# Later placement of the last residual block's split, squares and norm statistics within the first feed-forward unit of each layer, on ScalarE and VectorE

A Trainium2 kernel in raw Bass, reviewed for correctness before it was run.

## The reference

~~~python
import jax, jax.numpy as jnp
from jax import lax
import numpy as np
D_MODEL = 2048
BATCH = 1
SEQ = 256
DEPTH = 2
CHUNK = 64
HEAD_DIM = 64
N_Q_HEADS = 16
N_KV_HEADS = 2
GQA_GROUP = N_Q_HEADS // N_KV_HEADS
ATTN_WIDTH = N_Q_HEADS * HEAD_DIM
KV_WIDTH = N_KV_HEADS * HEAD_DIM
WINDOW = 128
WINDOW_CHUNKS = WINDOW // CHUNK
CONV_CH = D_MODEL - ATTN_WIDTH
CONV_WIDTH = 31
SHORT_CONV_WIDTH = 3
SHORT_CONV_CH = D_MODEL
EVEN_IN = 2 * CONV_CH + ATTN_WIDTH + 2 * KV_WIDTH
ODD_IN = 3 * SHORT_CONV_CH
D_FF = -(-8 * D_MODEL // (3 * 256)) * 256
N_EVEN = (DEPTH + 1) // 2
N_ODD = DEPTH // 2
RMS_EPS = 1e-6
LN_EPS = 1e-5
MASK_VALUE = -1e30
kernel_name = 'hybrid_conformer_swa_shortconv_encoder'
def rms_norm(x, g):
    x32 = x.astype(jnp.float32)
    y = x32 * lax.rsqrt(jnp.mean(x32 * x32, axis=-1, keepdims=True) + RMS_EPS)
    return (y * g.astype(jnp.float32)).astype(x.dtype)
def layer_norm(x, g, b):
    x32 = x.astype(jnp.float32)
    mu = jnp.mean(x32, axis=-1, keepdims=True)
    xc = x32 - mu
    var = jnp.mean(xc * xc, axis=-1, keepdims=True)
    y = xc * lax.rsqrt(var + LN_EPS) * g.astype(jnp.float32) + b.astype(jnp.float32)
    return y.astype(x.dtype)
def causal_depthwise_conv(x, w):
    k, c = w.shape
    return lax.conv_general_dilated(
        x, w[:, None, :].astype(x.dtype), window_strides=(1,), padding=[(k - 1, 0)],
        dimension_numbers=('NWC', 'WIO', 'NWC'), feature_group_count=c)
def alibi_slopes():
    return jnp.exp2(-8.0 * jnp.arange(1, N_Q_HEADS + 1, dtype=jnp.float32) / N_Q_HEADS)
def banded_sink_attention(q, k, v, sinks):
    b, t = q.shape[0], q.shape[1]
    nc = t // CHUNK
    pad = WINDOW - CHUNK
    qc = q.reshape(b, nc, CHUNK, N_KV_HEADS, GQA_GROUP, HEAD_DIM)
    kp = jnp.pad(k, ((0, 0), (pad, 0), (0, 0), (0, 0))).reshape(b, nc + WINDOW_CHUNKS - 1, CHUNK, N_KV_HEADS, HEAD_DIM)
    vp = jnp.pad(v, ((0, 0), (pad, 0), (0, 0), (0, 0))).reshape(b, nc + WINDOW_CHUNKS - 1, CHUNK, N_KV_HEADS, HEAD_DIM)
    kb = jnp.concatenate([kp[:, i:i + nc] for i in range(WINDOW_CHUNKS)], axis=2)
    vb = jnp.concatenate([vp[:, i:i + nc] for i in range(WINDOW_CHUNKS)], axis=2)
    scale = HEAD_DIM ** -0.5
    scores = jnp.einsum('bcqkgd,bcskd->bckgqs', qc, kb).astype(jnp.float32) * scale
    dist = jnp.abs(pad + jnp.arange(CHUNK)[:, None] - jnp.arange(WINDOW)[None, :]).astype(jnp.float32)
    alibi = (-alibi_slopes()[:, None, None] * dist[None]).reshape(N_KV_HEADS, GQA_GROUP, CHUNK, WINDOW)
    key_pos = jnp.arange(nc)[:, None] * CHUNK - pad + jnp.arange(WINDOW)[None, :]
    valid = (key_pos >= 0)[None, :, None, None, None, :]
    scores = jnp.where(valid, scores + alibi, MASK_VALUE)
    sink = sinks.astype(jnp.float32).reshape(N_KV_HEADS, GQA_GROUP)[None, None, :, :, None, None]
    sink_col = jnp.broadcast_to(sink, scores.shape[:-1] + (1,))
    probs = jax.nn.softmax(jnp.concatenate([scores, sink_col], axis=-1), axis=-1)[..., :-1]
    out = jnp.einsum('bckgqs,bcskd->bcqkgd', probs.astype(v.dtype), vb)
    return out.reshape(b, t, ATTN_WIDTH)
def conv_attention_mixer(h, w_in, w_out, dw_w, dw_b, ln_g, ln_b, qn_g, kn_g, sinks):
    b, t, _ = h.shape
    z = h @ w_in
    s1 = CONV_CH
    s2 = 2 * CONV_CH
    s3 = s2 + ATTN_WIDTH
    s4 = s3 + KV_WIDTH
    a, gate, q, k, v = jnp.split(z, [s1, s2, s3, s4], axis=-1)
    u = a * jax.nn.sigmoid(gate)
    u = causal_depthwise_conv(u, dw_w) + dw_b
    u = jax.nn.silu(layer_norm(u, ln_g, ln_b))
    q = rms_norm(q.reshape(b, t, N_Q_HEADS, HEAD_DIM), qn_g)
    k = rms_norm(k.reshape(b, t, N_KV_HEADS, HEAD_DIM), kn_g)
    v = v.reshape(b, t, N_KV_HEADS, HEAD_DIM)
    o = banded_sink_attention(q, k, v, sinks)
    return jnp.concatenate([u, o], axis=-1) @ w_out
def short_conv_mixer(h, w_in, conv_w, w_out):
    bg, cg, u = jnp.split(h @ w_in, 3, axis=-1)
    y = bg * causal_depthwise_conv(cg * u, conv_w)
    return y @ w_out
def swiglu_ffn(h, w_gate, w_up, w_down):
    return (jax.nn.silu(h @ w_gate) * (h @ w_up)) @ w_down
def setup_inputs(seed: int = 0) -> dict:
    key = jax.random.key(seed)
    ks = jax.random.split(key, 20)
    f32 = jnp.float32
    res_scale = (2.0 * DEPTH) ** -0.5
    def nrm(k, shape, s):
        return jax.random.normal(k, shape, f32) * s
    return {
        'x': jax.random.normal(ks[0], (BATCH, SEQ, D_MODEL), f32),
        'mix_norm_g': 1.0 + nrm(ks[1], (DEPTH, D_MODEL), 0.02),
        'ffn_norm_g': 1.0 + nrm(ks[2], (DEPTH, D_MODEL), 0.02),
        'hy_w_in': nrm(ks[3], (N_EVEN, D_MODEL, EVEN_IN), D_MODEL ** -0.5),
        'hy_w_out': nrm(ks[4], (N_EVEN, D_MODEL, D_MODEL), D_MODEL ** -0.5 * res_scale),
        'conv_dw_w': nrm(ks[5], (N_EVEN, CONV_WIDTH, CONV_CH), CONV_WIDTH ** -0.5),
        'conv_dw_b': nrm(ks[6], (N_EVEN, CONV_CH), 0.02),
        'conv_ln_g': 1.0 + nrm(ks[7], (N_EVEN, CONV_CH), 0.02),
        'conv_ln_b': nrm(ks[8], (N_EVEN, CONV_CH), 0.02),
        'q_norm_g': 1.0 + nrm(ks[9], (N_EVEN, HEAD_DIM), 0.02),
        'k_norm_g': 1.0 + nrm(ks[10], (N_EVEN, HEAD_DIM), 0.02),
        'attn_sinks': nrm(ks[11], (N_EVEN, N_Q_HEADS), 1.0),
        'sc_w_in': nrm(ks[12], (N_ODD, D_MODEL, ODD_IN), D_MODEL ** -0.5),
        'sc_conv_w': nrm(ks[13], (N_ODD, SHORT_CONV_WIDTH, SHORT_CONV_CH), SHORT_CONV_WIDTH ** -0.5),
        'sc_w_out': nrm(ks[14], (N_ODD, SHORT_CONV_CH, D_MODEL), SHORT_CONV_CH ** -0.5 * res_scale),
        'ffn_w_gate': nrm(ks[15], (DEPTH, D_MODEL, D_FF), D_MODEL ** -0.5),
        'ffn_w_up': nrm(ks[16], (DEPTH, D_MODEL, D_FF), D_MODEL ** -0.5),
        'ffn_w_down': nrm(ks[17], (DEPTH, D_FF, D_MODEL), D_FF ** -0.5 * res_scale),
    }
def reference(x, mix_norm_g, ffn_norm_g, hy_w_in, hy_w_out, conv_dw_w, conv_dw_b, conv_ln_g,
              conv_ln_b, q_norm_g, k_norm_g, attn_sinks, sc_w_in, sc_conv_w, sc_w_out,
              ffn_w_gate, ffn_w_up, ffn_w_down):
    for layer in range(DEPTH):
        h = rms_norm(x, mix_norm_g[layer])
        i = layer // 2
        if layer % 2 == 0:
            x = x + conv_attention_mixer(h, hy_w_in[i], hy_w_out[i], conv_dw_w[i], conv_dw_b[i],
                                         conv_ln_g[i], conv_ln_b[i], q_norm_g[i], k_norm_g[i],
                                         attn_sinks[i])
        else:
            x = x + short_conv_mixer(h, sc_w_in[i], sc_conv_w[i], sc_w_out[i])
        h = rms_norm(x, ffn_norm_g[layer])
        x = x + swiglu_ffn(h, ffn_w_gate[layer], ffn_w_up[layer], ffn_w_down[layer])
    return x
_drawn_inputs = setup_inputs
def setup_inputs(seed=0):
    import zlib
    import numpy as np
    out = dict(_drawn_inputs(seed))
    spreads = {}
    factors = {'mix_norm_g': 3.378,
     'ffn_norm_g': 4.727,
     'conv_dw_b': 4.867,
     'conv_ln_g': 8.0,
     'conv_ln_b': 8.0,
     'q_norm_g': 8.0,
     'k_norm_g': 8.0,
     'attn_sinks': 3.106}
    for name, (base, spread) in spreads.items():
        noise = np.random.default_rng([zlib.crc32(name.encode()), seed]).standard_normal(out[name].shape)
        drawn = base * np.exp(spread * noise) if base else spread * noise
        out[name] = __import__('jax').numpy.asarray(drawn.astype(out[name].dtype))
    for name, factor in factors.items():
        out[name] = (out[name] * factor).astype(out[name].dtype)
    return out
~~~

## The kernel before

This version passed the check below.

Parts that the change does not touch are left out, as marked.

~~~python
from contextlib import ExitStack
import concourse.bass as bass
from concourse import mybir
F32 = mybir.dt.float32
F32R = mybir.dt.float32r
ALU = mybir.AluOpType
ACT = mybir.ActivationFunctionType
AX_X = mybir.AxisListType.X
P = 128
NB = 512
RING = 4
SLOT_K = 2
HB = NB // 2
HALF_K = 2 * SLOT_K
PRODUCTS = 8
SK = 3
UNIT_OPS = 17
PRODUCT_PLACES = {0: 0, 1: 1, 3: 0, 5: 3, 6: 0, 9: 2, 12: 3}
MADE = {3: 1, 6: 2, 9: 3, 12: 4}
REST_K = ((3, 7), (8, 9), (10, 11), (12, 13), (14, 15))
CHUNKS = ((0, 3), (3, 7), (7, 11))
RMS_EPS = 1e-6
LN_EPS = 1e-5
def ds(start, size):
    return bass.ds(start, size)
class Plan:
# ... lines 27 to 46 left out
    def unit(self, name):
        self.units[name] = (len(self.units), self.slots, list(self.pair_uses))
        for i in range(UNIT_OPS):
            self.operand(i not in PRODUCT_PLACES, False)
        self.pair_uses = [uses + 1 for uses in self.pair_uses]
    def job(self, name, pair, k_tiles, adds=False, slot_k=SLOT_K):
# ... lines 53 to 68 left out
def encoder_kernel(nc, x_in, w_in, w_out, sc_in, sc_out, w_gate, w_up, w_down, cols_in, tables_in, out):
    SEQ, D = x_in.shape
    FF = w_gate.shape[2]
    DEPTH = w_gate.shape[0]
    TT = SEQ // P
    KD = D // P
    KF = FF // P
    NJ = D // NB
    NF = FF // NB
    BK = NB // P
    HD, HQ, HKV = 64, 16, 2
    GQ = HQ // HKV
    AW = HQ * HD
    CC = D - AW
    KC = CC // P
    TAPS = 31
    PAD = TAPS - 1
    KVW = HKV * HD
    assert TT == 2 and DEPTH == 2 and KVW == P and 2 * KVW == HB and CC == 2 * NB and AW == 2 * NB
    SD = KD // SLOT_K
    SN = KD // HALF_K
    SH = SD // 2
    KY = max(u1 - u0 for u0, u1 in CHUNKS) * BK
    assert CHUNKS[-1][1] == NF and KD == 16 and SK == 3
    MIXG, FFNG = 0, DEPTH * KD
    DWW = FFNG + DEPTH * KD
    DWB = DWW + KC * TAPS
    LNG = DWB + KC
    LNB = LNG + KC
    SCW = LNB + KC
    QG = SCW + 3 * KD
    KG = QG + HD
    SINK = KG + HD
    NCOLS = SINK + HQ
# ... lines 103 to 116 left out
    OUT_ORDER = ((0, 0), (0, 1), (1, 0), (1, 1), (0, 2), (1, 2), (0, 3), (1, 3))
    for g, nb in OUT_ORDER:
        plan.job(("attn_out", g, nb), nb % 2, KC // 2, adds=(g == 1))
    P_GROUPS = (2, 4, 2, 4)
    P_BEFORE = (0, 2, 6, 8)
# ... lines 122 to 143 left out
    OUT_PAIRS = (0, 1, 2, 0)
# ... lines 145 to 191 left out
    JOB, GROUP, HIGH, LOW, SLOTS = plan.jobs, plan.groups, plan.highs, plan.lows, plan.slots
    UNIT_BASE = [o0 for _, o0, _ in plan.units.values()]
    UNIT_OF = {o0 + i: o0 for _, o0, _ in plan.units.values() for i in range(UNIT_OPS)}
    UNIT, LOAD, ON_POOL, LOW_COUNT = plan.units, plan.load_of, plan.on_pool, plan.low_count
    with ExitStack() as ctx:
        def sb(name, shape, dt=F32, stack=ctx):
            return stack.enter_context(nc.sbuf_tensor(name, shape, dt))
        def sem(name):
            return ctx.enter_context(nc.semaphore(name))
# ... lines 201 to 255 left out
        with ExitStack() as late:
            late.enter_context(nc.sbuf_tensor("s_raw_too", [P, 4, SK, NB], F32))
            late.enter_context(nc.sbuf_tensor("xS_too", [P, 2, SK, SK, P], F32))
# ... lines 259 to 269 left out
        LATE_JOBS = [(name, h) for h in range(2) for name in ("g1", "a1")]
        SHARE = 24
# ... lines 272 to 279 left out
        ALL_TAPS = len(dve_taps)
        acc_place = {2: 0, 3: 1, 5: 0, 6: 1, 7: 0}
        FIRST_TAP, SECOND_TAPS = JOB["kv"][0] + 5, JOB[("g1", 0)][0] + 13
# ... lines 283 to 287 left out
        def pool_adds(n):
            return sum(not starts_sum(*step) for step in pool_taps[:n + 1])
        banks = [ctx.enter_context(nc.psum_tensor(f"pair{p}", [P, TT, NB], F32)) for p in range(3)]
        pairs = [[banks[p][:, t, :] for t in range(TT)] for p in range(3)]
        tbank = [ctx.enter_context(nc.psum_tensor(f"tbank{b}", [P, NB], F32)) for b in range(2)]
# ... lines 293 to 458 left out
        def _(pool):
# ... lines 460 to 464 left out
            def add_taps(a, b):
                for n in range(a, min(b, len(pool_taps))):
# ... lines 467 to 469 left out
                    pool.wait_ge(product_ready, n + 1)
                    if not starts_sum(c, k - 1):
                        pool.wait_ge(pool_tap_done, pool_adds(pool_taps.index((c, k - 1))))
                    nc.gpsimd.tensor_tensor(cv[:, c, :], products[:, n % PRODUCTS, :], cv[:, c, :],
# ... lines 474 to 482 left out
        def _(pe):
            def slots(job, q0, q1, hi, lo, k0=0, last=None, adds=False):
                s0, pair, uses = JOB[job]
                last = q1 if last is None else last
                if q0 == 0 and not adds and uses:
                    pe.wait_ge(pair_read[pair], uses)
                for q in range(q0, q1):
# ... lines 490 to 492 left out
                    for kk in range(SLOT_K):
                        k = k0 + SLOT_K * q + kk
                        first, end = (q == 0 and kk == 0 and not adds), (q == last - 1 and kk == SLOT_K - 1)
                        for t in range(TT):
                            o = pairs[pair][t][:, :]
# ... lines 498 to 570 left out
            def x_transposes(norm, b):
                for t in range(TT):
                    transposes(("x", norm, b, t),
                               [xs[:, t, b * NB + k * P:b * NB + (k + 1) * P] for k in range(BK)])
            def x_split(norm, b):
                pe.wait_ge(lo_ready, LOW[("x", norm, b, TT - 1)] + 1)
            def read_out(job):
# ... lines 578 to 636 left out
            for b in range(NJ):
                x_split(0, b)
                slots("g0", 2 * b, 2 * b + 2, x_hi, x_lo, last=SD)
                if b + 2 < NJ:
# ... lines 641 to 754 left out
            def unit(layer, i, before=None, norm=None, last_out=None):
# ... lines 756 to 758 left out
                c = pairs[1][0][:, :]
                if norm is not None:
                    pe.wait_ge(lo_ready, LOW[("x", norm, 0, 0)] + 1)
                pe.wait_ge(pair_read[2], uses[2])
                product(o, a, xT_hi[:, 0:SK, tok(0)], xT_lo[:, 0:SK, tok(0)], True)
                if norm is not None:
                    pe.wait_ge(lo_ready, LOW[("s4", norm)] + 1)
                pe.wait_ge(pair_read[1], uses[1])
                product(o + 1, c, xS_hi[:, 2, :, :], xS_lo[:, 2, :, :], True, False)
                rest(o + 2, 0, 1, (False, True))
                if norm is not None:
                    read_out(last_out)
                    x_transposes(norm, NJ - 1)
                product(o + 3, e, xT_hi[:, 0:SK, tok(1)], xT_lo[:, 0:SK, tok(1)], True)
                if norm is not None:
                    x_split(norm, 2)
                rest(o + 4, 1, 1, (False, False))
                if before is not None:
                    y_transposes(layer, before)
                pe.wait_ge(pair_read[0], uses[0])
# ... lines 779 to 785 left out
                rest(o + 10, 1, 0, (False, False))
                if norm is not None:
                    x_split(norm, 3)
                rest(o + 11, 3, 1, (False, False))
                product(o + 12, a2, xT_hi[:, 4:4 + SK, tok(1)], xT_lo[:, 4:4 + SK, tok(1)], False, False)
# ... lines 791 to 794 left out
            def down(layer, ch, norm_after=None):
# ... lines 796 to 806 left out
                slots(("end", layer, ch, 1), 0, 2, y_hi, y_lo, k0=SLOT_K * (n - 2), adds=True)
                if norm_after is None:
                    slots(d[2], 0, n, y_hi, y_lo)
                    slots(d[3], 0, n, y_hi, y_lo)
# ... lines 811 to 832 left out
            for b in range(2):
                x_split(2, b)
                slots(("cg", 0), 2 * b, 2 * b + 2, x_hi, x_lo, last=SD)
            read_out(("down", 0, len(CHUNKS) - 1, NJ - 1))
            x_transposes(2, NJ - 1)
            x_split(2, 2)
            slots(("cg", 0), 4, 6, x_hi, x_lo, last=SD)
            x_split(2, 3)
            slots(("cg", 0), 6, SD, x_hi, x_lo)
            for j in range(NJ):
# ... lines 843 to 869 left out
        def _(act):
# ... lines 871 to 909 left out
            def sums_highs_second(norm):
                x_highs(norm, 1)
                sum_high(norm, 2, xT_hi[:, 0:SK, tok(1)], raw0[:, 1, 0:SK, :])
                sum_high(norm, 3, xS_hi[:, 0, :, :], raw0[:, 0, 0:SK, :])
                sum_high(norm, 4, xS_hi[:, 2, :, :], sums[:, 1, 0:SK, :])
            def x_highs(norm, b):
                for t in range(TT):
                    high_of_scaled(("x", norm, b, t), xT_hi, slice(BK * b, BK * (b + 1)), t)
# ... lines 918 to 921 left out
            def copy_group(name, dest):
# ... lines 923 to 927 left out
                nc.scalar.activation(dest, src, ACT.Copy).then_inc(t_read[b], 1)
            def x_squares(b):
                for t in range(TT):
                    link(nc.scalar.activation(junk[:, :], xs[:, t, blk(b)], ACT.Square,
# ... lines 932 to 951 left out
            for b in range(NJ):
                x_highs(0, b)
                highs(max(2 * b, 1), 2 * b + 2)
                x_squares(b)
            norm_root(0)
            def read_by_other(job):
# ... lines 958 to 1031 left out
            highs_and_taps(q10 + 3, q10 + 5)
            root_of(1)
            highs_and_taps(q10 + 5, q10 + 8)
            query_copies(0)
            highs_and_taps(q10 + 8, z0 + 3)
            exps(0)
            read_pair("q1", ACT.Copy, q_tok[:, :, NB:2 * NB])
            query_squares(1)
            highs_and_taps(z0 + 3, z0 + 5)
            exps(1)
            prob_copies(0, 0, 2)
            highs_and_taps(z0 + 5, z0 + 6)
            root_of(2)
            highs_and_taps(z0 + 6, z0 + 7)
            read_by_other("a0")
            read_narrow(("g1", 0), ACT.Sigmoid, gated[:, :, 0:HB])
            highs_and_taps(z0 + 7, z0 + 8)
            prob_copies(1, 0, 2)
            highs_and_taps(z0 + 8, z0 + 9)
            prob_copies(1, 2, 4)
            highs_and_taps(z0 + 9, z0 + 10)
            query_copies(1)
            highs_and_taps(z0 + 10, z0 + 12)
            heads_highs(0)
            highs_and_taps(z0 + 12, z0 + 13)
            u1_copy(0)
            exps(2)
            highs_and_taps(z0 + 13, z0 + 15)
            exps(3)
            prob_copies(2, 0, 2)
            highs_and_taps(z0 + 15, z0 + 17)
            read_narrow(("g1", 1), ACT.Sigmoid, gated[:, :, HB:NB])
            highs_and_taps(z0 + 17, z0 + 18)
            prob_copies(3, 0, 2)
            highs_and_taps(z0 + 18, ao0 + 3)
            prob_copies(3, 2, 4)
            highs_and_taps(ao0 + 3, ao0 + 4)
            u1_copy(1)
            highs_and_taps(ao0 + 4, ao0 + 6)
            heads_highs(1)
            highs_and_taps(ao0 + 6, ao0 + 17)
            s0 = co0
            act.wait_ge(meansq_ready, 1)
            nc.scalar.activation(idle[:, :], meansq[:, :], ACT.Sqrt).then_inc(act_step, 1)
            for q in range(KC // 2):
                act.wait_ge(cv_centered, q + 1)
                nc.scalar.activation(ln_sq[:, 2 * q:2 * q + 2, :], cv[:, 2 * q:2 * q + 2, :],
                                     ACT.Square).then_inc(ln_sq_ready, 1)
            highs(ao0 + 17, ao0 + 19)
            act.wait_ge(ln_v_ready, 1)
            nc.scalar.activation(ln_r[:, :], ln_v[:, :], ACT.Sqrt).then_inc(ln_root_ready, 1)
            steps[0] += 1
            act.wait_ge(act_step, steps[0])
            link(nc.scalar.activation(idle[:, :], meansq[:, :], ACT.Silu))
            highs(ao0 + 19, ao0 + 20)
            for q in range(KC // 2):
                act.wait_ge(ln_scaled, q + 1)
                for c in range(2 * q, 2 * q + 2):
                    ins = nc.scalar.activation(cv[:, c, :], cv[:, c, :], ACT.Silu,
                                               bias=col(LNB + c), scale=col(LNG + c))
                ins.then_inc(silu_done, 1)
                act.wait_ge(silu_done, q + 1)
                nc.scalar.activation(uT_hi[:, 2 * q:2 * q + 2, :], cv[:, 2 * q:2 * q + 2, :],
                                     ACT.Copy).then_inc(hi_ready, 1)
            at = s0 + 4
            for nb in range(1, NJ):
                after = s0 + SH * nb + 2
                highs(at, after + 3)
                at = after + 3
                if nb == 1:
                    sums_highs_first(1)
                elif nb == 2:
                    sums_highs_second(1)
                else:
                    x_highs(1, nb - 1)
                x_squares(nb - 1)
            def silus(layer, i):
                n, o, uses = UNIT[(layer, i)]
                act.wait_ge(pair_read[0], uses[0] + 1)
                if n:
                    act.wait_ge(mixed_ready, n)
                for t in range(TT):
                    ins = nc.scalar.activation(gated[:, t, :], snap[:, t, :], ACT.Silu, scale=rstd[:, t:t + 1])
                ins.then_inc(gated_ready, 1)
            def snapshot(n, o):
                act.wait_ge(w_used, o + 1)
                if n:
                    act.wait_ge(gated_ready, n)
                nc.scalar.activation(snap[:, 0, :], pairs[2][0][:, :], ACT.Copy).then_inc(snapped, 1)
            def y_highs(layer, i):
                k = BK * (i - [u0 for u0, u1 in CHUNKS if u0 <= i][-1])
                for t in range(TT):
                    high_of_group(("y", layer, i, t), yT_hi, slice(k, k + BK), t)
            def unit(layer, i, at, before=None, norm=None):
                n, o, _ = UNIT[(layer, i)]
                highs(at, o + 4)
                if before is not None:
                    silus(layer, before)
                snapshot(n, o)
                highs(o + 4, o + 7)
                if norm is not None:
                    x_highs(norm, NJ - 1)
                    x_squares(NJ - 1)
                highs(o + 7, o + 8)
                if before is not None:
                    y_highs(layer, before)
                highs(o + 8, o + 9)
                if norm is not None:
                    norm_root(norm)
                highs(o + 9, o + 10)
                highs(o + 10, o + 13)
                highs(o + 13, o + 17)
                if norm is not None:
                    act.wait_ge(rstd_ready, norm + 1)
                return o + 17
            def down(layer, ch, at, norm_after=None):
                u0, u1 = CHUNKS[ch]
                n = chunk_slots(ch)
                d = [JOB[("down", layer, ch, nb)][0] for nb in range(NJ)]
                highs(at, d[0] + 4)
                silus(layer, u1 - 1)
                highs(d[0] + 4, d[1] + 4)
                y_highs(layer, u1 - 1)
                if norm_after is None:
                    end = d[3] + n
                    highs(d[1] + 4, end)
                    return end
                highs(d[1] + 4, d[2] + 5)
                x_highs(norm_after, 0)
                x_squares(0)
                highs(d[2] + 5, d[2] + 8)
                x_highs(norm_after, 1)
                x_squares(1)
                highs(d[2] + 8, d[3] + 7)
                x_highs(norm_after, 2)
                x_squares(2)
                return d[3] + 7
            def ffn(layer, norm, at, norm_after):
                for ch, (u0, u1) in enumerate(CHUNKS):
                    at = unit(layer, u0, at, None, norm if u0 == 0 else None)
                    for i in range(u0 + 1, u1):
                        at = unit(layer, i, at, i - 1)
                    at = down(layer, ch, at, norm_after if u1 == NF else None)
                return at
            at = ffn(0, 1, at, 2)
            def mixer_block(j):
                s0 = JOB[("cg", j)][0]
                if j:
                    act.wait_ge(pair_read[1], JOB[("cu", j)][2])
                read_pair(("cg", j), ACT.Copy, gated)
                highs(s0 + SD + 3, s0 + 2 * SD + 7)
                if j:
                    act.wait_ge(c3_done, 3 * BK * j)
                for t in range(TT):
                    n, b, _ = GROUP[("c", j, t)]
                    act.wait_ge(t_ready, n + 1)
                    nc.scalar.activation(cT[:, :, 2 + t * P:2 + (t + 1) * P], bank4(b),
                                         ACT.Copy).then_inc(t_read[b], 1)
                highs(s0 + 2 * SD + 7, s0 + 3 * SD + 3)
                pair = JOB[("bg", j)][1]
                act.wait_ge(w_used, s0 + 3 * SD)
                for t in range(TT):
                    ins = nc.scalar.activation(bg_tok[:, t, :], pairs[pair][t][:, :], ACT.Copy,
                                               scale=rstd[:, t:t + 1])
                ins.then_inc(pair_read[pair], 1)
                highs(s0 + 3 * SD + 3, s0 + 3 * SD + 4)
            s0 = JOB[("cg", 0)][0]
            highs(at, s0 + 7)
            x_highs(2, NJ - 1)
            x_squares(NJ - 1)
            norm_root(2)
            highs(s0 + 7, s0 + SD + 3)
            act.wait_ge(rstd_ready, 3)
            mixer_block(0)
            for j in range(1, NJ):
                s0 = JOB[("cg", j)][0]
                highs(s0 + 4, s0 + 7)
                for t in range(TT):
                    high_of_scaled(("z", j - 1, t), zT_hi, slice(BK * (j - 1), BK * j), t)
                highs(s0 + 7, s0 + SD + 3)
                mixer_block(j)
            at = s0 + 3 * SD + 4
            for nb in range(NJ):
                after = JOB[("sc_out", nb)][0] + 4
                highs(at, after + 3)
                at = after + 3
                if nb == 0:
                    for t in range(TT):
                        high_of_scaled(("z", NJ - 1, t), zT_hi, slice(KD - BK, KD), t)
                else:
                    if nb == 1:
                        sums_highs_first(3)
                    elif nb == 2:
                        sums_highs_second(3)
                    else:
                        x_highs(3, nb - 1)
                    x_squares(nb - 1)
            ffn(1, 3, at, None)
        @block.vector
        def _(dve):
            steps = [0]
            def link(ins):
                steps[0] += 1
                ins.then_inc(dve_step, 1)
                dve.wait_ge(dve_step, steps[0])
            def lows(s_from, s_to):
                for o in range(s_from, min(s_to, SLOTS)):
                    if ON_POOL[o]:
                        continue
                    at = (slice(None), o % RING, tiles_of(o))
                    dve.wait_ge(w_hi_ready, o + 1)
                    nc.vector.tensor_tensor(w_lo[at], raw(o), w_hi[at].bitcast(F32),
                                            ALU.subtract).then_inc(w_lo_dve, 1)
            def gain(norm, b):
                base = (MIXG if norm % 2 == 0 else FFNG) + (norm // 2) * KD
                return col(base + BK * b, BK).unsqueeze(2).to_broadcast([P, BK, P])
            def x_split(norm, b):
                for t in range(TT):
                    n, bank, _ = GROUP[("x", norm, b, t)]
# ... lines 1251 to 1312 left out
            def newton_step(dest, r, tmp):
                return nc.vector.scalar_tensor_tensor(dest, tmp, 1.5, r, ALU.add, ALU.mult)
            def norm_stats(norm):
                dve.wait_ge(sumsq_ready, norm + 1)
                link(nc.vector.reduce_sum(meansq[:, :], sumsq[:, :, :], AX_X))
# ... lines 1318 to 1371 left out
            for b in range(NJ):
                x_split(0, b)
                lows(max(2 * b, 1), 2 * b + 1)
            norm_stats(0)
            def read_by_other(job):
                _, pair, uses = JOB[job]
# ... lines 1378 to 1504 left out
            conv_taps(taps, U1_TAPS)
            u_copied(("u1", 1))
            taps = lows_and_taps(ao0 + 5, ao0 + 7, U1_TAPS, 0, ALL_TAPS)
            heads_lows(1)
            taps = conv_taps(taps, taps + 10)
            taps = lows_and_taps(ao0 + 7, ao0 + 10, taps, 10, ALL_TAPS)
            add_pair(("attn_out", 1, 0), 0, 2)
            taps = lows_and_taps(ao0 + 10, ao0 + 12, taps, 10, ALL_TAPS)
            add_pair(("attn_out", 1, 1), 1, 2)
            taps = lows_and_taps(ao0 + 12, ao0 + 16, taps, 11, ALL_TAPS)
            add_pair(("attn_out", 1, 2), 2, 2)
            conv_taps(taps, ALL_TAPS)
            lows(ao0 + 16, ao0 + 18)
            n, b, _ = GROUP["mean"]
            dve.wait_ge(tap_done, len(dve_taps))
            dve.wait_ge(pool_tap_done, pool_adds(len(pool_taps) - 1))
            dve.wait_ge(t_ready, n + 1)
            for q in range(KC // 2):
                part = cv[:, 2 * q:2 * q + 2, :]
                nc.vector.tensor_tensor(part, part, tbank[b][:, 0:SEQ].unsqueeze(1).to_broadcast([P, 2, SEQ]),
                                        ALU.subtract).then_inc(cv_centered, 1)
            lows(ao0 + 18, ao0 + 20)
            dve.wait_ge(cv_centered, KC // 2)
            nc.vector.memset(junk[:, 0:2], 0.0).then_inc(t_read[b], 1)
            n, b2, _ = GROUP["var"]
            dve.wait_ge(t_ready, n + 1)
            nc.vector.tensor_scalar(ln_v[:, :], tbank[b2][:, 0:SEQ], LN_EPS, None, ALU.add).then_inc(t_read[b2], 1)
            dve.wait_ge(t_read[b2], GROUP["var"][2] + 1)
            nc.vector.memset(junk[:, 2:4], 0.0).then_inc(ln_v_ready, 1)
            dve.wait_ge(ln_root_ready, 1)
            newton_root(ln_v[:, :], ln_r[:, :], ln_t[:, :])
            link(newton_step(ln_r[:, :], ln_r[:, :], ln_t[:, :]))
            for q in range(KC // 2):
                part = cv[:, 2 * q:2 * q + 2, :]
                nc.vector.tensor_tensor(part, part, ln_r[:, :].unsqueeze(1).to_broadcast([P, 2, SEQ]),
                                        ALU.mult).then_inc(ln_scaled, 1)
            add_pair(("attn_out", 1, 3), 3, 2)
            for q in range(KC // 2):
                dve.wait_ge(hi_ready, HIGH[("ln", q)] + 1)
                nc.vector.tensor_tensor(uT_lo[:, 2 * q:2 * q + 2, :], cv[:, 2 * q:2 * q + 2, :],
                                        uT_hi[:, 2 * q:2 * q + 2, :].bitcast(F32), ALU.subtract).then_inc(lo_ready, 1)
            s0 = JOB[("conv_out", 0)][0]
            at = s0 + 4
            for nb in range(NJ - 1):
                done = s0 + SH * (nb + 1)
                lows(at, done + 3)
                add_pair(("conv_out", nb), nb, SH)
                lows(done + 3, done + 5)
                at = done + 5
                if nb == 0:
                    sums_first(1)
                elif nb == 1:
                    sums_second(1)
                else:
                    x_split(1, nb)
            def remake(n, step, dest, a, b):
                nc.vector.tensor_tensor(s_raw[:, dest, :, :], s_raw[:, a, :, :], s_raw[:, b, :, :],
                                        ALU.subtract).then_inc(t_made, 1)
            def bank_sum(dest, bank, source):
                return nc.vector.tensor_tensor(dest, bank, source, ALU.add)
            def gate_sums(layer, i):
                n, o, uses = UNIT[(layer, i)]
                dve.wait_ge(w_used, o + UNIT_OPS)
                dve.wait_ge(u3_ready, n + 1)
                bank_sum(snap[:, 0:2, :], banks[0][:, :, :], snap[:, 0:2, :]).then_inc(pair_read[0], 1)
            def up_sums(layer, i):
                n, o, uses = UNIT[(layer, i)]
                dve.wait_ge(w_used, o + 14)
                dve.wait_ge(pair_read[2], uses[2] + 1)
                bank_sum(snap[:, 2:4, :], banks[1][:, :, :], snap[:, 2:4, :]).then_inc(pair_read[1], 1)
            def multiply(layer, i):
                n, o, uses = UNIT[(layer, i)]
                dve.wait_ge(pair_read[1], uses[1] + 1)
                dve.wait_ge(gated_ready, n + 1)
                nc.vector.tensor_tensor(mixed[:, :, :], snap[:, 2:4, :], gated[:, :, :],
                                        ALU.mult).then_inc(mixed_ready, 1)
            def y_lows(layer, i):
                k = BK * (i - [u0 for u0, u1 in CHUNKS if u0 <= i][-1])
                for t in range(TT):
                    low_of_group(("y", layer, i, t), yT_hi, yT_lo, slice(k, k + BK), t)
            def unit(layer, i, at, before=None, after=None, norm=None):
                n, o, uses = UNIT[(layer, i)]
                lows(at, o + 2)
                dve.wait_ge(s_loaded[2], 16 * (n + 1))
                remake(n, 1, 0, 2, 0)
                lows(o + 2, o + 3)
                if before is not None:
                    gate_sums(layer, before)
                if after is not None:
                    after()
                lows(o + 3, o + 4)
                if before is not None:
                    multiply(layer, before)
                else:
                    lows(o + 4, o + 5)
                dve.wait_ge(t_made, 4 * n + 1)
                remake(n, 2, 0, 1, 0)
                if before is not None:
                    lows(o + 4, o + 5)
                lows(o + 5, o + 7)
                if norm is not None:
                    x_split(norm, NJ - 1)
                dve.wait_ge(t_made, 4 * n + 2)
                remake(n, 3, 2, 1, 2)
                lows(o + 7, o + 8)
                if before is not None:
                    y_lows(layer, before)
                lows(o + 8, o + 9)
                if norm is not None:
                    norm_stats(norm)
                lows(o + 9, o + 10)
                remake(n, 4, 3, 3, 0)
                dve.wait_ge(w_used, o + 7)
                if n:
                    dve.wait_ge(gated_ready, n)
                bank_sum(snap[:, 1, :], pairs[2][0], snap[:, 0, :]).then_inc(u2_ready, 1)
                lows(o + 10, o + 11)
                dve.wait_ge(u2_ready, n + 1)
                if n:
                    dve.wait_ge(mixed_ready, n)
                bank_sum(snap[:, 2, :], pairs[2][1], snap[:, 1, :]).then_inc(w_sum_ready, 1)
                lows(o + 11, o + 13)
                dve.wait_ge(w_used, o + 10)
                dve.wait_ge(w_sum_ready, n + 1)
                bank_sum(snap[:, 1, :], pairs[2][0], snap[:, 1, :]).then_inc(u3_ready, 1)
                lows(o + 13, o + 14)
                dve.wait_ge(u3_ready, n + 1)
                bank_sum(snap[:, 3, :], pairs[2][1], snap[:, 1, :]).then_inc(pair_read[2], 1)
                lows(o + 14, o + 17)
                up_sums(layer, i)
                return o + 17
            def add_down(layer, ch, nb, last):
                s0, pair, _ = JOB[("down", layer, ch, nb)]
                dve.wait_ge(w_used, last)
                for t in range(TT):
                    ins = nc.vector.scalar_tensor_tensor(xs[:, t, blk(nb)], pairs[pair][t][:, :], rstd[:, t:t + 1],
                                                         xs[:, t, blk(nb)], ALU.mult, ALU.add)
                ins.then_inc(pair_read[pair], 1)
            def down(layer, ch, at, norm_after=None):
                u0, u1 = CHUNKS[ch]
                n = chunk_slots(ch)
                d = [JOB[("down", layer, ch, nb)][0] for nb in range(NJ)]
                e = [JOB[("end", layer, ch, nb)][0] for nb in range(2)]
                lows(at, d[0] + 3)
                gate_sums(layer, u1 - 1)
                lows(d[0] + 3, d[0] + 4)
                multiply(layer, u1 - 1)
                lows(d[0] + 4, d[1] + 4)
                y_lows(layer, u1 - 1)
                lows(d[1] + 4, e[1] + 3)
                add_down(layer, ch, 0, e[1])
                lows(e[1] + 3, d[2] + 3)
                add_down(layer, ch, 1, d[2])
                if norm_after is None:
                    lows(d[2] + 3, d[3] + 3)
                    add_down(layer, ch, 2, d[3])
                    lows(d[3] + 3, d[3] + n)
                    return d[3] + n
                lows(d[2] + 3, d[2] + 5)
                x_split(norm_after, 0)
                lows(d[2] + 5, d[2] + 8)
                x_split(norm_after, 1)
                lows(d[2] + 8, d[3] + 3)
                add_down(layer, ch, 2, d[3])
                lows(d[3] + 3, d[3] + 7)
                x_split(norm_after, 2)
                lows(d[3] + 7, d[3] + n + 3)
                add_down(layer, ch, 3, d[3] + n)
                return d[3] + n + 3
            def ffn(layer, norm, at, last_out, norm_after):
                def after_chunk():
                    add_down(layer, ch - 1, NJ - 1, UNIT[(layer, u0)][1])
                for ch, (u0, u1) in enumerate(CHUNKS):
                    if ch == 0:
                        at = unit(layer, 0, at, None, last_out, norm)
                    else:
                        at = unit(layer, u0, at, None, after_chunk)
                    for i in range(u0 + 1, u1):
                        at = unit(layer, i, at, i - 1)
                    at = down(layer, ch, at, norm_after if u1 == NF else None)
                return at
            def last_conv_out():
                add_pair(("conv_out", NJ - 1), NJ - 1, SH)
            at = ffn(0, 1, at, last_conv_out, 2)
            s0 = JOB[("cg", 0)][0]
            lows(at, s0 + 7)
            x_split(2, NJ - 1)
            norm_stats(2)
            at = s0 + 7
            nc.vector.memset(cT[:, :, 0:2], 0.0)
            def gate_block(j):
                k = slice(BK * j, BK * (j + 1))
                for t in range(TT):
                    n, b, _ = GROUP[("z", j, t)]
                    dve.wait_ge(t_ready, n + 1)
                    nc.vector.tensor_tensor(scaled[:, t, :, :], bank4(b), zc[:, :, tok(t)],
                                            ALU.mult).then_inc(t_read[b], 1)
                for t in range(TT):
                    dve.wait_ge(hi_ready, HIGH[("z", j, t)] + 1)
                    nc.vector.tensor_tensor(zT_lo[:, k, tok(t)], scaled[:, t, :, :],
                                            zT_hi[:, k, tok(t)].bitcast(F32), ALU.subtract).then_inc(lo_ready, 1)
            def mixer_block(j):
                s0 = JOB[("cg", j)][0]
                dve.wait_ge(pair_read[0], JOB[("cg", j)][2] + 1)
                multiply_pair(("cu", j))
                lows(s0 + 2 * SD + 3, s0 + 2 * SD + 7)
                for t in range(TT):
                    _, b, uses = GROUP[("c", j, t)]
                    dve.wait_ge(t_read[b], uses + 1)
                for tap in range(3):
                    for k in range(BK):
                        w = col(SCW + k * 3 + tap + 3 * BK * j)
                        src = cT[:, k, tap:tap + SEQ]
                        if tap:
                            dve.wait_ge(c3_done, BK * (tap - 1) + k + 1 + 3 * BK * j)
                            ins = nc.vector.scalar_tensor_tensor(zc[:, k, :], src, w, zc[:, k, :], ALU.mult, ALU.add)
                        else:
                            ins = nc.vector.tensor_scalar(zc[:, k, :], src, w, None, ALU.mult)
                        ins.then_inc(c3_done, 1)
                lows(s0 + 2 * SD + 7, s0 + 3 * SD + 4)
            lows(at, s0 + 2 * SD + 3)
            mixer_block(0)
            for j in range(1, NJ):
                s0 = JOB[("cg", j)][0]
                lows(s0 + 4, s0 + 7)
                dve.wait_ge(c3_done, 3 * BK * j)
                gate_block(j - 1)
                lows(s0 + 7, s0 + 2 * SD + 3)
                mixer_block(j)
            at = s0 + 3 * SD + 4
            for nb in range(NJ):
# ... lines 1736 to 1745 left out
                else:
                    x_split(3, nb - 1)
                if nb == NJ - 1:
                    break
# ... lines 1750 to 1781 left out
def kernel(**inputs):
# ... lines 1783 to 1794 left out
    args = [nc.dram_tensor(name, a.shape, mb.dt.from_np(a.dtype), kind="ExternalInput").ap()
            for name, a in arrays.items()]
    shape = v["x"].shape
    out = nc.dram_tensor("out_y", shape[1:], mb.dt.float32, kind="ExternalOutput").ap()
# ... lines 1799 to 1802 left out
~~~

## The change

In the first unit of each feed-forward, the last block of the normalised input and the RMS statistics sit between the weight splits that feed TensorE. The change spreads this work out. The split of block `NJ - 1` moves to just before slot `o + 9`, its squares move behind slot `o + 11`, and the root and reciprocal statistics move near the end of the unit. TensorE needs the block only at slot `o + 11`, and `rstd` is first needed after the unit, so the weight highs and lows should reach TensorE sooner.

~~~diff
--- before.py
+++ after.py
@@ -1128,20 +1128,21 @@
                 if before is not None:
                     silus(layer, before)
                 snapshot(n, o)
                 highs(o + 4, o + 7)
-                if norm is not None:
-                    x_highs(norm, NJ - 1)
-                    x_squares(NJ - 1)
                 highs(o + 7, o + 8)
                 if before is not None:
                     y_highs(layer, before)
                 highs(o + 8, o + 9)
                 if norm is not None:
+                    x_highs(norm, NJ - 1)
+                highs(o + 9, o + 12)
+                if norm is not None:
+                    x_squares(NJ - 1)
+                highs(o + 12, o + 15)
+                if norm is not None:
                     norm_root(norm)
-                highs(o + 9, o + 10)
-                highs(o + 10, o + 13)
-                highs(o + 13, o + 17)
+                highs(o + 15, o + 17)
                 if norm is not None:
                     act.wait_ge(rstd_ready, norm + 1)
                 return o + 17
             def down(layer, ch, at, norm_after=None):
@@ -1601,18 +1602,16 @@
                 remake(n, 2, 0, 1, 0)
                 if before is not None:
                     lows(o + 4, o + 5)
                 lows(o + 5, o + 7)
-                if norm is not None:
-                    x_split(norm, NJ - 1)
                 dve.wait_ge(t_made, 4 * n + 2)
                 remake(n, 3, 2, 1, 2)
                 lows(o + 7, o + 8)
                 if before is not None:
                     y_lows(layer, before)
                 lows(o + 8, o + 9)
                 if norm is not None:
-                    norm_stats(norm)
+                    x_split(norm, NJ - 1)
                 lows(o + 9, o + 10)
                 remake(n, 4, 3, 3, 0)
                 dve.wait_ge(w_used, o + 7)
                 if n:
@@ -1629,9 +1628,12 @@
                 bank_sum(snap[:, 1, :], pairs[2][0], snap[:, 1, :]).then_inc(u3_ready, 1)
                 lows(o + 13, o + 14)
                 dve.wait_ge(u3_ready, n + 1)
                 bank_sum(snap[:, 3, :], pairs[2][1], snap[:, 1, :]).then_inc(pair_read[2], 1)
-                lows(o + 14, o + 17)
+                lows(o + 14, o + 16)
+                if norm is not None:
+                    norm_stats(norm)
+                lows(o + 16, o + 17)
                 up_sums(layer, i)
                 return o + 17
             def add_down(layer, ch, nb, last):
                 s0, pair, _ = JOB[("down", layer, ch, nb)]
~~~

## The check

The check is the build for the chip, then a run in the instruction-level simulator with its race detector on. The run must end, and the outputs must be finite and agree with the reference within bounds. The ways it can end:

A. it passes
B. a data race: two accesses to the same memory (SBUF, PSUM or DRAM) that nothing orders, a PSUM bank conflict among them
C. a semaphore race: a wait that different increments can meet, or an increment or clear that is not ordered with a wait and can change what the wait sees
D. deadlock or hang: instructions wait on each other for ever, whether the build finds the cycle, the simulator stops, or the run times out
E. NaN or inf turns up in an output or on the way
F. wrong values: finite, but they differ from the reference by more than the check allows
G. a read of memory that was never written or still holds another tile's data, or an access out of bounds
H. the build refuses the kernel: no space, an operand or instruction that the hardware rules do not allow, or a check of the builder such as low-precision accumulation
I. the chip stops the program with an error

## The review, before the run

The change adds no buffer and no semaphore. It only reorders work on ScalarE and VectorE inside `unit(...)` when `norm is not None`, that is, unit 0 of each layer with norms 1 and 3. The main risk is the order of cross-engine waits. Below, `o` is the unit's first slot.

**Block split against TensorE.** TensorE transposes block 3 before slot `o + 3` and calls `x_split(norm, 3)` just before `rest(o + 11, 3, 1)`.
- VectorE now splits after `lows(o + 8, o + 9)`, and ScalarE runs `x_highs` after `highs(o + 8, o + 9)`.
- Both stand at `w_hi_ready` = o + 9. With `RING = 4`, slot `o + 8` should need only slot `o + 4` to be used, and TensorE reaches that without block 3.
- No later group of `lo_ready` or `hi_ready` falls in between, because `before` is None in this unit. The numbering holds.

**Remakes.** Moving `x_split` away from in front of `remake(n, 3, 2, 1, 2)` removes no needed order.
- The explicit `dve.wait_ge(t_made, 4 * n + 2)` remains.
- The new contents of place 2 are first read for slot `o + 9`.
- `remake(n, 4, 3, 3, 0)` still follows `lows(o + 9, o + 10)`, whose wait puts the highs of `o + 5` and `o + 6` in the past.

**Squares.** `x_squares(NJ - 1)` still follows `x_highs`, hence VectorE's scaling, the transposes and the residual add.
- ScalarE reaches it after `highs(o + 9, o + 12)`. Slot `o + 9` needs the third remake and slot `o + 11` needs `o + 7` used; both come without the statistics.
- The next writes to `xs` come in the chunk's `down`, behind `norm_stats` on VectorE.

**`rstd`.** ScalarE still ends the unit with `act.wait_ge(rstd_ready, norm + 1)`, and VectorE's own readers come later. Numerics do not change.

**Statistics handshake: the place that deserves the least trust.** `norm_root` takes the square root of `meansq`, which VectorE produces in `norm_stats` with `reduce_sum(meansq[:, :], sumsq[:, :, :], AX_X)`. ScalarE therefore has to wait there for VectorE. The two calls are safe only if neither engine needs a later slot from the other first.

- Before: ScalarE had done `highs(o + 8, o + 9)` and VectorE `lows(o + 8, o + 9)`. Both stood at o + 9.
- After, on ScalarE: `highs(o + 12, o + 15)` covers slots `o + 12` to `o + 14`, so `w_hi_ready` is o + 15. Then comes `norm_root(norm)`. Slot `o + 15` is only in `highs(o + 15, o + 17)`, behind it.
- After, on VectorE: `lows(o + 14, o + 16)` covers slots `o + 14` and `o + 15`, and only then comes `norm_stats(norm)`. For slot `o + 15` the helper executes `dve.wait_ge(w_hi_ready, o + 1)` on its own slot index, which here is base o + 16.

VectorE waits for the sixteenth high of the unit. ScalarE will not make it until VectorE has produced `meansq`. VectorE will not produce `meansq` until it passes that wait. This is a cycle.

One escape would be `if ON_POOL[o]: continue` skipping slot `o + 15` on VectorE. The plan builds every unit slot with `self.operand(i not in PRODUCT_PLACES, False)`. The body of `operand` is not shown, but the first argument fits the load flag and the False fits `on_pool`. Unit lows then stay on VectorE, as its slot-by-slot schedule also suggests.

The other escape would be an extra `w_hi_ready` increment. That would make every low's wait pass one slot early, which the passing version rules out.

TensorE does not break the cycle. It can finish slot `o + 14` and then lacks the low of `o + 15`. Loads and GpSimd make no `meansq` and no highs. The stop comes in unit 0 of layer 0, with norm 1, on the first pass.

**Races before that point.** The moved accesses keep their semaphores (`t_ready`, `hi_ready`, `lo_ready`, `sumsq_ready`), and later placement only lengthens the life of the transpose banks, which have no other user in this unit. Nothing seen would be reported earlier.

Chances: A 4%, B 2%, C 1%, D 91%, E 0.5%, F 0.5%, G 0.5%, H 0.3%, I 0.2%.

Forecast: D

## The result

The version deadlocked.

~~~text
DeadlockException: Deadlock detected!
simulate(): machine quiescent with 60 timeline(s) still parked — deadlock:
  core 0 I-13541: parked on SemWait { wait: SyncWait { sync_type: semaphore, id: 135, ant_name: Some("meansq_ready"), wait_mode: sem_ge_imm, wait_value: Some(2), wait_reg: None }, receive_overhead_ns: 8 }
  core 0 I-13543: parked on DeviceAcquire { device: Engine { engine: Activation, component: WAIT_STAGE }, role: OTHER, parts: DeviceParts { mask: 65535, mode: 0 } }
  core 0 I-16707: parked on SemWait { wait: SyncWait { sync_type: semaphore, id: 110, ant_name: Some("w_hi_ready"), wait_mode: sem_ge_imm, wait_value: Some(100), wait_reg: None }, receive_overhead_ns: 7 }
  core 0 I-16709: parked on DeviceAcquire { device: Engine { engine: DVE, component: WAIT_STAGE }, role: OTHER, parts: DeviceParts { mask: 65535, mode: 0 } }
  core 0 I-16711: parked on DeviceAcquire { device: Engine { engine: DVE, component: WAIT_STAGE }, role: OTHER, parts: DeviceParts { mask: 65535, mode: 0 } }
  core 0 I-16713: parked on DeviceAcquire { device: Engine { engine: DVE, component: WAIT_STAGE }, role: OTHER, parts: DeviceParts { mask: 65535, mode: 0 } }
  core 0 I-16715: parked on DeviceAcquire { device: Engine { engine: DVE, component: WAIT_STAGE }, role: OTHER, parts: DeviceParts { mask: 65535, mode: 0 } }
  core 0 I-16717: parked on DeviceAcquire { device: Engine { engine: DVE, component: WAIT_STAGE }, role: OTHER, parts: DeviceParts { mask: 65535, mode: 0 } }
  core 0 I-16719: parked on DeviceAcquire { device: Engine { engine: DVE, component: WAIT_STAGE }, role: OTHER, parts: DeviceParts { mask: 65535, mode: 0 } }
  core 0 I-16721: parked on DeviceAcquire { device: Engine { engine: DVE, component: WAIT_STAGE }, role: OTHER, parts: DeviceParts { mask: 65535, mode: 0 } }
  core 0 I-1822: parked on SemWait { wait: SyncWait { sync_type: semaphore, id: 110, ant_name: Some("w_hi_ready"), wait_mode: sem_ge_imm, wait_value: Some(136), wait_reg: None }, receive_overhead_ns: 35 }
  core 0 I-1824: parked on DeviceAcquire { device: Engine { engine: Pool, component: WAIT_STAGE }, role: OTHER, parts: DeviceParts { mask: 65535, mode: 0 } }
  core 0 I-1826: parked on DeviceAcquire { device: Engine { engine: Pool, component: WAIT_STAGE }, role: OTHER, parts: DeviceParts { mask: 65535, mode: 0 } }
  core 0 I-1828: parked on DeviceAcquire { device: Engine { engine: Pool, component: WAIT_STAGE }, role: OTHER, parts: DeviceParts { mask: 65535, mode: 0 } }
[cut]
~~~

## The repair

A later version passed the same check. Against the failing version:

~~~diff
--- before.py
+++ after.py
@@ -1132,22 +1132,22 @@
                 highs(o + 7, o + 8)
                 if before is not None:
                     y_highs(layer, before)
                 highs(o + 8, o + 9)
                 if norm is not None:
                     x_highs(norm, NJ - 1)
                 highs(o + 9, o + 12)
                 if norm is not None:
                     x_squares(NJ - 1)
-                highs(o + 12, o + 15)
+                highs(o + 12, o + 16)
                 if norm is not None:
                     norm_root(norm)
-                highs(o + 15, o + 17)
+                highs(o + 16, o + 17)
                 if norm is not None:
                     act.wait_ge(rstd_ready, norm + 1)
                 return o + 17
             def down(layer, ch, at, norm_after=None):
                 u0, u1 = CHUNKS[ch]
                 n = chunk_slots(ch)
                 d = [JOB[("down", layer, ch, nb)][0] for nb in range(NJ)]
                 highs(at, d[0] + 4)
                 silus(layer, u1 - 1)
~~~

## Why

**The lines.** On ScalarE the failing version has, in this order:

- `highs(o + 12, o + 15)`
- `norm_root(norm)`
- `highs(o + 15, o + 17)`

On VectorE it has, in this order:

- `lows(o + 14, o + 16)`
- `norm_stats(norm)`
- `lows(o + 16, o + 17)`

Both upper bounds are exclusive. Before its statistics call ScalarE has made the highs up to slot `o + 14`. VectorE, before its own call, must make the low of slot `o + 15`. The two calls sit one slot apart.

**The two waits.** Inside `lows`, each slot that is not skipped through `ON_POOL` runs `dve.wait_ge(w_hi_ready, o + 1)` on its own index. For slot `o + 15` that asks for unit base + 16. ScalarE has given base + 15, and the next increment is in `highs(o + 15, o + 17)`, later in its code than `norm_root(norm)`. ScalarE stops in `norm_root`, waiting for `meansq_ready`. VectorE produces `meansq` in `norm_stats` (`reduce_sum(meansq[:, :], sumsq[:, :, :], AX_X)`), later in its code than `lows(o + 14, o + 16)`.

So each waiter stands ahead of the instruction that would release the other, and both streams run in order. The cycle is closed.

**The tool text with numbers.** Instruction I-13541 waits for `meansq_ready` at 2. That fits norm 1, whose `rstd_ready` wait is also written as `norm + 1`. I-13543 is held at the Activation wait stage.

I-16707 waits for `w_hi_ready` at 100, which is the low of slot 99. If 99 is `o + 15`, the base is 84 and ScalarE stopped at 84 + 15 = 99, one short. Seven more instructions are held at the DVE wait stage.

The Pool wait gives a second check on the base. It asks for `w_hi_ready` at 136, which would be slot 135. From base 84, the three units of chunk `(0, 3)` take 3 × 17 = 51 slots, and 84 + 51 = 135. So Pool appears to be waiting for the first slot after those units, and, if it takes its lows in order, none of the slots 99 to 134 was left to it. The review's first escape, a low skipped through `ON_POOL`, does not apply: VectorE itself waits for 100.

**The repair.** `highs(o + 12, o + 16)` makes the sixteenth high before `norm_root(norm)`. `w_hi_ready` then reaches base + 16, VectorE passes the low of slot `o + 15`, and `norm_stats` runs. `highs(o + 16, o + 17)` only gives the rest its new start, so that no high is made twice. The low of slot `o + 16` comes after `norm_stats` on VectorE, so ScalarE can hold that high back.

This cures the order itself: no wait was removed or weakened. The repair's diff has no other changed line. The moved `x_highs`, `x_squares` and `x_split` stay where the failing version put them, so they are not part of the fault.

Moving the statistics ahead of slot `o + 15` on VectorE, with `lows(o + 14, o + 15)` and then `lows(o + 15, o + 17)`, should also align the two engines (not run).

**What is not settled.** The bodies of `highs` and `norm_root`, the end of `norm_stats` and the slot plan are left out. The base 84 is therefore inferred from the two wait values. The log is cut, so TensorE's wait is not visible. Layer 1 uses the same code with norm 3 and would meet the same order, but the failing run did not get there.

## On a chip

A chip would be expected to hang in the same place: the cycle is in the two engines' program order and does not depend on timing. The Trainium skill's "Debugging Trainium Hangs" page names an unsatisfiable set of semaphore waits as a cause of hangs, and its "PSUM — Partial Sum Buffer" page calls the ScalarE and VectorE queues strict FIFO. A chip run of this version is not run.

## The review in hindsight

The review was right: it named `w_hi_ready` and ScalarE's wait for `meansq`, the two waits that the tool then showed. The tool names no unit, but its wait values fit the unit that the review named. The step that decided it was to write down, for each engine, the highest slot finished before its statistics call. ScalarE had `w_hi_ready` at base + 15, while VectorE's `lows(o + 14, o + 16)` needed base + 16.

It also looked for ways out of the cycle. The weaker of these was the reading of `self.operand(i not in PRODUCT_PLACES, False)`, whose body is left out. The review marked it as an inference, and the Pool wait at 136 in the log later agreed with it.

One sentence goes further than the code shown: TensorE "can finish slot `o + 14` and then lacks the low of `o + 15`". The TensorE lines there are left out and the log is cut, so TensorE's position stays open. The forecast did not depend on it.

## What to carry to other kernels

When a handshake between two engines is moved within streams that also pass work slot by slot, write the last slot each engine finishes before its side of the handshake. The consumer of slots must not need one there that the producer makes only after the handshake. With exclusive range ends, compare the largest wait value with the increments already issued: here 100 against 99 was the whole fault.
